# A change to a kernel

A Trainium2 kernel in raw Bass. Each change is traced through the code before it is run; then its result is given, and at the end why.

## The inputs

From the reference program:

~~~python
D_MODEL = 1024
BATCH = 1
SEQ = 256
DEPTH = 1
PLE_DIM = 256
EPS = 1e-6
SSD_HEADS = 16
SSD_HEAD_DIM = 64
SSD_INNER = SSD_HEADS * SSD_HEAD_DIM
SSD_GROUPS = 2
SSD_STATE = 64
SSD_CONV = 4
SSD_CHUNK = 128
SSD_CONV_CH = SSD_INNER + 2 * SSD_GROUPS * SSD_STATE
ATT_HEADS = 16
ATT_HEAD_DIM = 64
ATT_INNER = ATT_HEADS * ATT_HEAD_DIM
MOBA_BLOCK = 256
MOBA_TOPK = 3
MOBA_QCHUNK = 16
ROPE_THETA = 10000.0
IN_SPLITS = (SSD_INNER, SSD_CONV_CH, SSD_HEADS, ATT_INNER, ATT_INNER, ATT_INNER, D_MODEL, D_MODEL)
IN_WIDTH = 7440
N_GROUPS = 4
EXPERTS_PER_GROUP = 8
TOPK_IN_GROUP = 2
D_EXPERT = 256
CHUNK = 64
HEAD_SIZE = 64
D_RWKV = D_MODEL
N_RWKV_HEADS = D_RWKV // HEAD_SIZE
D_CONV = D_MODEL
CONV_WIDTH = 31
D_DECAY_LORA = 64
D_AAA_LORA = 64
D_GATE_LORA = 128
D_FF = 4 * D_MODEL
N_BRANCHES = 2
RMS_EPS = 1e-6
LN_EPS = 1e-5
GN_EPS = 64e-5
DECAY_OFFSET = 0.5
COL_RKV = 3 * D_RWKV
COL_GLU = 2 * D_CONV
COL_GATE = N_BRANCHES * D_MODEL
_drawn_inputs = setup_inputs
def setup_inputs(seed=0):
    out = dict(first_inputs(seed))
    for name, value in second_inputs(seed + 1).items():
        if name != "x":
            out[name + "_2"] = value
    return out
def setup_inputs(seed=0):
    import zlib
    import numpy as np
    out = dict(_drawn_inputs(seed))
    spreads = {}
    factors = {'b_router_group': 8.0,
     'b_router_expert': 3.037,
     'ple_norm_w': 5.988,
     'b_gate_2': 3.402,
     'aaa_a0_2': 4.016,
     'k_k_2': 47.617,
     'k_a_2': 3.591,
     'ln_x_g_2': 4.08,
     'ln_x_b_2': 8.0,
     'conv_b_2': 4.31,
     'conv_ln_g_2': 3.192,
     'conv_ln_b_2': 8.0,
     'norm_ff_g_2': 3.181}
    for name, (base, spread) in spreads.items():
        noise = np.random.default_rng([zlib.crc32(name.encode()), seed]).standard_normal(out[name].shape)
        drawn = base * np.exp(spread * noise) if base else spread * noise
        out[name] = __import__('jax').numpy.asarray(drawn.astype(out[name].dtype))
    for name, factor in factors.items():
        out[name] = (out[name] * factor).astype(out[name].dtype)
    return out
~~~

## The kernel

This version passes the check below. Parts that the changes do not touch are left out, as marked.

~~~python
import math
from contextlib import ExitStack
import numpy as np
import concourse.bass as bass
from concourse import mybir
F32 = mybir.dt.float32
F32R = mybir.dt.float32r
I32 = mybir.dt.int32
ALU = mybir.AluOpType
ACT = mybir.ActivationFunctionType
AX = mybir.AxisListType
ds = bass.ds
P = 128
SEQ = 256
NT = SEQ // P
D = 1024
KC = D // P
# ... lines 18 to 22 left out
TW = 512
QF = 2 * TW
RING = 4
MOE_RING = 12
PROJ_RING = 6
C_Z, C_XBC, C_DT, C_Q, C_K, C_V, C_GS, C_GA = 0, 1024, 2304, 2320, 3344, 4368, 5392, 6416
NH, DH = 16, 64
# ... lines 30 to 33 left out
Q_SSD = Q_IN + 4 * IN_T
Q_ATT = Q_SSD + 8
Q_OUT = Q_ATT + 8
Q_MOE = Q_OUT + 8
N_EXP = 32
DE = 256
Q_PLE = Q_MOE + 6 * N_EXP
# ... lines 41 to 53 left out
        at = sum(x.shape[1] for x in parts)
# ... lines 55 to 66 left out
        pick = ((i64[:, None] // m) % 2 == 1) & (i64[None, :] // m == i64[:, None] // m - 1)
# ... lines 68 to 84 left out
        self.eng, self.sem, self.base, self.n = eng, sem, 0, 0
    def mark(self, ins):
        ins.then_inc(self.sem, 1)
        self.n += 1
    def settle(self):
        self.eng.wait_ge(self.sem, self.base + self.n)
    def step(self, ins):
        self.mark(ins)
        self.settle()
# ... lines 94 to 100 left out
class Again:
    def __init__(self, sem, before):
        self.sem, self.before = sem, before
    def at(self, n):
        return self.sem, self.before + n
def wait_from(eng, sem, value):
    if not (isinstance(value, int) and value <= 0):
# ... lines 108 to 114 stand in the diff
_shown = [0] * MOE_RING
for _n in range(Q_END):
    _shown[slot(_n)] += 32 if Q_MOE <= _n < Q_PLE else 16
    RAW_DONE.append(_shown[slot(_n)])
    LOW_DONE.append(sum(split_by_vector(m) == split_by_vector(_n) for m in range(_n + 1)))
def at_turn(counts, n, i, per):
    if not per:
        return counts[n]
# ... lines 123 to 129 stand in the diff
    ctx = ExitStack()
    with ctx:
# ... lines 132 to 139 left out
        cols = sb("cols", [P, len(NORMS), KC])
        mul = sb("mul", [P, 3, KC])
        xres = sb("xres", [P, NT, D])
        t0h = sb("t0h", [P, KC, SEQ], F32R)
        t0l = sb("t0l", [P, KC, SEQ], F32R)
        t1h = sb("t1h", [P, 4, SEQ], F32R)
        t1l = sb("t1l", [P, 4, SEQ], F32R)
        proj_at = nc.sbuf_base
# ... lines 148 to 152 left out
        bank = [ctx.enter_context(nc.psum_tensor(f"bank{b}", [P, 512], F32)) for b in range(8)]
        def con(name):
            a, b = CONST[name]
            return const[:, a:b]
        ident = con("ident")
# ... lines 158 to 165 left out
        def rounded_over(base, name, at, *shape):
            return nc.alloc_sbuf_tensor_at(name, [P, *shape], F32R, offset=base + 4 * at)
# ... lines 168 to 182 left out
        dve_order = sem("dve_order")
# ... lines 184 to 191 left out
        def raw_event(n):
            s = slot(n)
            if s < PROJ_RING:
                return raw_full[s], 0
# ... lines 196 to 202 stand in the diff
        def load(sp, n, pairs, i=0, per=0):
            before = n - (MOE_RING if Q_MOE + RING <= n < Q_PLE else RING)
            if before >= 0:
                wait_low(sp, before, i, per)
            for dst, src in pairs:
                sp.dma_start(dst, src).then_inc(raw_event(n)[0], 16)
        def split_high(act, n, i=0, per=0, width=QF):
            s = n % RING
            full, loaded = raw_event(n)
            act.wait_ge(full, at_turn(RAW_DONE, n, i, per) + loaded)
            wait_from(act, quarter_done, n - RING + 1 + per * i)
            nc.scalar.activation(whi[:, s, 0:width], raw_of(n)[:, 0:width], ACT.Copy).then_inc(hi_ready, 1)
        def split_low(eng, n, i=0, per=0, width=QF):
            s = n % RING
            eng.wait_ge(hi_ready, n + 1 + per * i)
            ins = (nc.vector if split_by_vector(n) else nc.gpsimd).tensor_tensor(
                wlo[:, s, 0:width], raw_of(n)[:, 0:width], whi[:, s, 0:width].bitcast(F32), ALU.subtract)
            ins.then_inc(lo_by_dve if split_by_vector(n) else lo_by_pool, 1)
        def times(dst, hi, lo, wh, wl, first, last):
            nc.tensor.matmul(dst, hi, wh, start=first, stop=False)
            nc.tensor.matmul(dst, hi, wl, start=False, stop=False)
            return nc.tensor.matmul(dst, lo, wh, start=False, stop=last)
        def pair_view(buf, n, width):
            return buf[:, n % RING, 0:2 * width].rearrange("p (k n) -> p k n", k=2)
        def wide_quarter(pe, n, q, dst, hi, lo, width=TW, i=0, per=0, begun=False):
            wait_low(pe, n, i, per)
            wh, wl = pair_view(whi, n, width), pair_view(wlo, n, width)
            for t in range(NT):
                for kk in range(2):
                    k = 2 * q + kk
                    mm = times(dst[t][:, 0:width], hi[:, k, t * P:(t + 1) * P], lo[:, k, t * P:(t + 1) * P],
                               wh[:, kk, :], wl[:, kk, :], k == 0 and not begun, k == KC - 1)
            mm.then_inc(quarter_done, 1)
# ... lines 236 to 249 left out
        def square_product(pe, n, hi, lo, waits, turn=None):
            for s, v in waits:
                pe.wait_ge(s, v)
            for c in range(2):
                for q in range(4):
                    if turn is not None and c == 0:
                        pe.wait_ge(*turn.done(2 * q + 2))
                    wide_quarter(pe, n + 4 * c + q, q, bank[2 * c:2 * c + 2], hi, lo)
# ... lines 258 to 270 left out
            def done(self, chunks=KC):
                return self.low, self.chunks + chunks
            def part(self, k):
                return bank[4 + k // 2][:, (k % 2) * SEQ:(k % 2) * SEQ + SEQ]
            def pe(self, pe, waits, banks=range(KC // 2)):
                for s, v in waits:
                    pe.wait_ge(s, v)
                for b in banks:
                    for kk in range(2):
                        for t in range(NT):
                            at = kk * SEQ + t * P
                            tr = nc.tensor.transpose(bank[4 + b][:, at:at + P], self.src[:, t, (2 * b + kk) * P:(2 * b + kk + 1) * P],
                                                     ident)
                    tr.then_inc(self.turned, 1)
            def act(self, act, used, chunks=range(KC)):
                wait_from(act, quarter_done, used)
                for k in chunks:
                    if k % 2 == 0:
                        act.wait_ge(*self.written(k // 2 + 1))
                    scale = 1.0 if self.gain is None else self.gain[:, k:k + 1]
                    nc.scalar.activation(self.hi[:, k, :], self.part(k), ACT.Copy if self.gain is None else ACT.Identity,
                                         scale=scale).then_inc(self.high, 1)
# ... lines 293 to 303 left out
        def in_rows(v):
            return v.rearrange("p (f k) -> p f k", k=KC)
        def by_chunk(v):
            return v.rearrange("p (k f) -> p f k", k=KC)
        class RmsNorm:
# ... lines 309 to 318 left out
            def ready(self, tiles=NT):
                return self.normed, NT * self.scaled_before + tiles
            def act_table(self, act):
                nc.scalar.activation(early[:, self.before:self.before + 1],
                                     ident[:, 0:1] if self.before else early[:, 0:1], ACT.Sqrt)
            def act_squares(self, act, part, ready):
                f = slice(part * D // self.parts, (part + 1) * D // self.parts)
                for t in range(NT):
                    act.wait_ge(*ready(t))
                    at = NT * part + t
                    nc.scalar.activation(self.xn[:, t, f], self.src[:, t, f], ACT.Square,
                                         accum_out=self.stat[:, at:at + 1]).then_inc(self.squared, 1)
            def act_root(self, act):
                act.wait_ge(self.mean, self.before + 1)
                nc.scalar.activation(self.stat[:, 0:NT], self.stat[:, 0:NT], ACT.Sqrt).then_inc(self.root, 1)
            def act(self, act, ready):
                self.act_table(act)
                for part in range(self.parts):
                    self.act_squares(act, part, lambda t: ready(part, t))
                self.act_root(act)
            def dve(self, dve, order, gain=None):
                self.dve_factor(dve, order)
                for t in range(NT):
                    if gain is None:
                        ins = nc.vector.tensor_scalar(by_chunk(self.xn[:, t, :]), in_rows(self.src[:, t, :]),
                                                      self.stat[:, t:t + 1], None, ALU.mult)
                    else:
                        ins = nc.vector.scalar_tensor_tensor(out=self.src[:, t, :], in0=self.src[:, t, :],
                                                             scalar=self.stat[:, t:t + 1], in1=gain, op0=ALU.mult,
# ... lines 348 to 363 stand in the diff
        norm_a = RmsNorm(xres, xn, stat)
        turn_a = Turn(xn, gain("attn_norm_w"), t0h, t0l)
# ... lines 366 to 391 left out
        dA_ready, cum_done, cum_ready, dec_arg, dec_ready = (
            sem(s) for s in ("dA_ready", "cum_done", "cum_ready", "dec_arg", "dec_ready"))
# ... lines 394 to 419 left out
        att_merged = sem("att_merged")
        turn_m = Turn(merged, None, t0h, t0l)
        mixed = sem("mixed")
# ... lines 423 to 456 left out
        def pool_stream(pool):
            with pool.Fori(0, IN_T) as j:
                for q in range(4):
                    split_low(pool, q, j, 4, 2 * IN_TW)
            with pool.Fori(0, (Q_ATT + 4 - Q_SSD) // 4) as j:
# ... lines 462 to 468 stand in the diff
            with pool.Fori(0, (ahead - Q_PLE) // 4) as j:
                for q in range(4):
                    split_low(pool, Q_PLE + q, j, 4)
# ... lines 472 to 478 left out
        def pe_in(pe):
            pe.wait_ge(consts_loaded, 32)
            turn_a.pe(pe, [norm_a.ready()])
            pe.wait_ge(*turn_a.done())
# ... lines 483 to 539 left out
                mm = nc.tensor.matmul(bank[6][:, 32 * t + 16:32 * t + 32], con("ones"), dA[:, t, :],
                                      start=True, stop=True)
# ... lines 542 to 747 left out
        def act_squares(act):
            act.wait_ge(y_gated, NT)
            act.wait_ge(diag_done, 8)
            for t in range(NT):
                for g in range(2):
                    nc.scalar.activation(xdt[:, t, 512 * g:512 * g + 512], y[:, t, 512 * g:512 * g + 512], ACT.Square,
                                         accum_out=stat[:, 2 * t + g:2 * t + g + 1]).then_inc(y_squared, 1)
            act.wait_ge(y_mean, 1)
            nc.scalar.activation(stat[:, 0:4], stat[:, 0:4], ACT.Sqrt).then_inc(y_root, 1)
# ... lines 757 to 792 left out
        def rotate(eng, ops, order, i):
# ... lines 794 to 800 left out
            for x in range(2):
                for a, c in ((0, C_Q), (1, C_K)):
# ... lines 803 to 811 left out
                    last = ops.tensor_tensor(o2, o2, rtmp[1], ALU.add)
# ... lines 813 to 822 left out
        def dve_attention(dve, order):
# ... lines 824 to 844 left out
            for c in range(2):
                dve.wait_ge(quarter_done, Q_ATT + 4 * c + 4)
                for t in range(NT):
# ... lines 848 to 850 left out
                    nc.vector.tensor_tensor(o, o, g, ALU.add).then_inc(att_merged, 1)
            split_low(dve, Q_OUT + 3)
            turn_m.dve(dve)
# ... lines 854 to 859 stand in the diff
                    nc.vector.tensor_tensor(o, o, bank[2 * c + t][:, :], ALU.add).then_inc(mixed, 1)
        def act_attention(act):
            def copy_qk(i):
                for x in range(2):
                    act.wait_ge(qk_turned, 2 * i + x + 1)
                    nc.scalar.copy(qkT[x].rearrange("p a s -> p (a s)"), bank[6 + x][:, :]).then_inc(qk_copied, 1)
            def step(i, more=True):
                for z in range(4):
# ... lines 868 to 872 left out
                    nc.scalar.activation(sc[z][:, P:384], sc[z][:, P:384], ACT.Exp, bias=amax[:, z, 1:2],
                                         scale=DH ** -0.5, accum_out=asum[:, x, 1, h:h + 1]).then_inc(exped, 1)
                for z in range(4):
                    act.wait_ge(p_turned, 4 * i + z + 1)
                    nc.scalar.copy(pT[z], bank[2 + z][:, 0:384]).then_inc(p_copied, 1)
# ... lines 878 to 884 left out
            turn_att.act(act, Q_ATT)
            for q in range(4, 8):
                split_high(act, Q_ATT + q)
# ... lines 888 to 893 stand in the diff
            def turn_qk(i):
                for x in range(2):
                    pe.wait_ge(rot_ready, 2 * i + x + 1)
                    for a in range(2):
                        for t in range(NT):
                            tr = nc.tensor.transpose(bank[6 + x][:, (2 * a + t) * P:(2 * a + t + 1) * P],
                                                     rot[x][:, a, t, :], ident)
                    tr.then_inc(qk_turned, 1)
# ... lines 902 to 934 left out
            step(PAIRS // 2 - 1, more=False)
# ... lines 936 to 942 stand in the diff
            assert at + n <= NT * IN_W
            v = pw[:, at:at + n]
            if len(shape) == 1:
                return v
            names = "abcd"[:len(shape)]
            return v.rearrange(f"p ({' '.join(names)}) -> p {' '.join(names)}", **dict(zip(names, shape)))
        NG, EG = 4, 8
        JOBS = NG + 1
        xgf = lay(0, KC, P)
        pick = lay(1024, JOBS, NT, P)
        back = lay(2304, JOBS, NT, P)
        ysum = lay(3840, D)
        sg = [lay(4864 + DE * x, DE) for x in range(2)]
        hid = [lay(5376 + DE * x, DE) for x in range(2)]
        comb = lay(5888, JOBS, EG)
        rw = lay(5928, KC, 36)
        rbias = lay(6216, 36)
        logit = lay(6252, NT, 36)
        one_g, key_g = lay(6324, NT, NG), lay(6332, NT, NG)
        key = lay(6340, NT, JOBS)
        eg = lay(6350, NT, NG, EG)
        el, one1, one2, tmp8 = (lay(6414 + 16 * j, NT, EG) for j in range(4))
        ew = lay(6478, NT, EG)
# ... lines 966 to 971 stand in the diff
        zero = sb("zero", [P, P], F32R)
        emb = lay(6600, NT, DE)
        ple = lay(7112, NT, D)
        logit_t = carve(4096, SEQ)[0:36]
        emb_t = carve(4352, 2, SEQ)
        w_emb = lay(10184, 2, D)
        fnw = lay(9160, D)
        sgate = lay(10184, NT, D)
        emb_turned, emb_copied, ple_copied = (sem(s) for s in ("emb_turned", "emb_copied", "ple_copied"))
# ... lines 981 to 987 stand in the diff
        exp_arg, exp_done, group_ready, ranked, picked = (
# ... lines 989 to 994 stand in the diff
        ysum_ready, scattered, x_added = (sem(s) for s in ("ysum_ready", "scattered", "x_added"))
        flag_ready = sem("flag_ready")
        ov = {s: sem("over_" + s) for s in ("loaded", "up", "silu", "hid", "turned", "copied", "down", "summed",
# ... lines 998 to 1012 left out
        def sp_experts(sp):
# ... lines 1014 to 1022 left out
            sp.wait_ge(quarter_done, Q_OUT + 1)
            for J in range(NG):
                n = first_of(J)
                if J:
                    with sp.Fori(0, 3) as i:
                        for b in range(2):
                            block(EG * J + 2 * i + b, n + 6 * b, i, U)
                for e in (6, 7) if J else range(EG):
# ... lines 1031 to 1109 stand in the diff
                for t in range(NT):
                    mm = nc.tensor.matmul(bank[2][:, 16 + EG * j:16 + EG * (j + 1)], pick[:, j, t, :], ew[:, t, :],
# ... lines 1112 to 1163 stand in the diff
            order.step(nc.vector.tensor_tensor(r1[5], r1[5], r1[3], ALU.mult))
            order.mark(nc.vector.tensor_tensor(r1[6], r1[5], r1[4], ALU.mult))
# ... lines 1166 to 1189 stand in the diff
                    for t in range(NT):
                        mm = nc.tensor.matmul(bank[6 + b][:, kk * P:(kk + 1) * P],
                                              xn[:, t, (4 * b + kk) * P:(4 * b + kk + 1) * P],
# ... lines 1193 to 1195 left out
        def dve_gather(dve, J):
            g = gain("moe_norm_w")
            for b in range(2):
                dve.wait_ge(gathered, 2 * J + b + 1)
                nc.vector.tensor_tensor(xgf[:, 4 * b:4 * b + 4, :], bank[6 + b][:, :].rearrange("p (k s) -> p k s", k=4),
                                        g[:, 4 * b:4 * b + 4].unsqueeze(2).to_broadcast([P, 4, P]),
                                        ALU.mult).then_inc(xg_raw, 1)
        def act_gather(act, J, par):
            act.wait_ge(xg_raw, 2 * J + 2)
            nc.scalar.activation(t0h[:, :, par * P:(par + 1) * P], xgf, ACT.Copy).then_inc(xg_high, 1)
        def dve_gather_low(dve, J, par):
            dve.wait_ge(xg_high, J + 1)
            s = slice(par * P, (par + 1) * P)
            nc.vector.tensor_tensor(t0l[:, :, s], xgf, t0h[:, :, s].bitcast(F32), ALU.subtract).then_inc(xg_low, 1)
        def pe_experts(pe):
# ... lines 1211 to 1229 left out
            def down(n, c, E, e_par, u, per, first=False, last=False):
# ... lines 1231 to 1234 left out
                for h in range(2):
# ... lines 1236 to 1239 left out
                    mm = nc.tensor.matmul(bank[4 + h][:, :], hl, whi[:, s, f], start=False, stop=last,
                                          skip_group_check=True)
                mm.then_inc(quarter_done, 1)
            def block(J, E, b, m, i=0, per=0, first=False, last=False):
# ... lines 1244 to 1249 left out
                    m += 4
                if first and J:
# ... lines 1252 to 1260 stand in the diff
                if J:
                    pe_scatter(pe, J)
# ... lines 1263 to 1270 left out
                block(J, EG * J + 6, 0, n + 36)
                if J < NG - 1:
# ... lines 1273 to 1278 stand in the diff
            for z in range(4):
                t, h = z // 2, z % 2
# ... lines 1281 to 1290 left out
        def act_experts(act):
# ... lines 1292 to 1294 left out
            def high(E, e_par):
                act.wait_ge(hid_turned, E + 1)
                nc.scalar.activation(t1h[:, 2 * e_par:2 * e_par + 2, 0:P],
                                     bank[2][:, 0:2 * P].rearrange("p (c s) -> p c s", c=2),
                                     ACT.Copy).then_inc(hid_high, 1)
            def block(E, b, m, gate_quarter, i=0, per=0, gather=None):
# ... lines 1301 to 1308 left out
                if gather is not None:
                    act_gather(act, gather, gather % 2)
# ... lines 1311 to 1317 stand in the diff
                block(EG * J + 1, 1, n + 6, n + 3)
                with act.Fori(1, 3) as i:
# ... lines 1320 to 1323 left out
        def dve_experts(dve):
            def hidden(J, e, E, e_par):
                dve.wait_ge(silu_done, E + 1)
                w = comb[:, ds(J, 1), ds(e, 1)].rearrange("p a b -> p (a b)")
                nc.vector.scalar_tensor_tensor(out=hid[e_par], in0=bank[e_par][:, DE:2 * DE], scalar=w, in1=sg[e_par],
                                               op0=ALU.mult, op1=ALU.mult).then_inc(hid_ready, 1)
            def low(E, e_par):
                dve.wait_ge(hid_high, E + 1)
                nc.vector.tensor_tensor(t1l[:, 2 * e_par:2 * e_par + 2, 0:P],
# ... lines 1333 to 1339 stand in the diff
                    dve.wait_ge(x_added, 4 * J)
                for h in range(2):
                    nc.vector.tensor_copy(ysum[:, 512 * h:512 * h + 512], bank[4 + h][:, :]).then_inc(ysum_ready, 1)
            def block(J, e, b, m, i=0, per=0):
                E = EG * J + e
# ... lines 1345 to 1351 stand in the diff
                    if e == 0:
                        group_done(J - 1)
# ... lines 1354 to 1379 left out
        def sp_overflow(sp):
            with sp.If(overflowing(sp) == 1):
                sp.wait_ge(xg_low, JOBS)
# ... lines 1383 to 1385 left out
                with sp.Fori(0, EG) as e:
                    sp.wait_ge(ov["zeroed"], e + 1)
                    for j, name in enumerate(("w_exp_gate", "w_exp_up")):
                        v = A[name][0].rearrange("g e (p k) n -> p (g e) k n", k=KC)[:, ds(g * EG + e, 1), :, :]
                        sp.dma_start(over_gu[:, :, DE * j:DE * j + DE].unsqueeze(1), v).then_inc(ov["loaded"], 16)
                    v = A["w_exp_down"][0].rearrange("g e (p k) n -> p (g e) k n", k=2)[:, ds(g * EG + e, 1), :, :]
# ... lines 1392 to 1397 stand in the diff
                with pe.Fori(0, EG) as e:
                    pe.wait_ge(ov["loaded"], 48 * e + 48)
# ... lines 1400 to 1404 left out
                    pe.wait_ge(ov["hid"], e + 1)
                    for c in range(2):
                        tr = nc.tensor.transpose(bank[2][:, c * P:(c + 1) * P],
                                                 hid[0].rearrange("p (f c) -> p f c", c=2)[:, :, c], ident)
                    tr.then_inc(ov["turned"], 1)
# ... lines 1410 to 1415 left out
                pe.wait_ge(ov["zeroed"], EG + 1)
                for z in range(4):
                    t, h = z // 2, z % 2
# ... lines 1419 to 1424 stand in the diff
                    act.wait_ge(ov["up"], e + 1)
                    nc.scalar.activation(sg[0], bank[0][:, 0:DE], ACT.Silu).then_inc(ov["silu"], 1)
        def dve_overflow(dve):
            with dve.If(overflowing(dve) == 1):
# ... lines 1429 to 1431 left out
                nc.vector.memset(ysum, 0.0).then_inc(ov["zeroed"], 1)
                with dve.Fori(0, EG) as e:
                    dve.wait_ge(ov["silu"], e + 1)
                    nc.vector.scalar_tensor_tensor(out=hid[0], in0=bank[0][:, DE:2 * DE],
                                                   scalar=comb[:, NG, ds(e, 1)], in1=sg[0],
                                                   op0=ALU.mult, op1=ALU.mult).then_inc(ov["hid"], 1)
# ... lines 1438 to 1442 left out
                    nc.vector.tensor_tensor(ysum[:, 512:D], ysum[:, 512:D], bank[5][:, :], ALU.add).then_inc(ov["zeroed"], 1)
# ... lines 1444 to 1603 left out
                            nc.tensor.matmul(dst[t][:, :], con("ones")[0:1, :], gate_bias[:, f], start=True, stop=False)
# ... lines 1605 to 1927 left out
        HALF = [slice(64 * a, 64 * a + 64) for a in range(2)]
# ... lines 1929 to 2758 left out
        def _(sp):
# ... lines 2760 to 2765 left out
            for t in range(NT):
                sp.wait_ge(*scaled_left.at(t + 1))
                sp.wait_ge(*scaled_right.at(t + 1))
                sp.dma_start(out[t * P:(t + 1) * P, :], xres[:, t, :]).then_inc(out_done, 16)
# ... lines 2770 to 2774 left out
        def _(act):
# ... lines 2776 to 2779 left out
                split_high(act, Q_IN + q, width=2 * IN_TW)
            act.wait_ge(consts_loaded, 32)
# ... lines 2782 to 2788 stand in the diff
            act_ple(act)
# ... lines 2790 to 2835 left out
~~~

## The check

Each version is built for the chip and then run in the instruction-level simulator with its race detector on. The run must end, and the outputs must be finite and agree with the reference within bounds. A version can fail by a data race, a semaphore race, a deadlock, NaN or inf, wrong values, a read of memory that it has not written, or a refusal by the build. The simulator fills memory that was never written with NaN and refuses most reads of bytes that still belong to an earlier tile. The race detector takes semaphore waits and drains, with what follows from them, as order. Queue order serves between TensorE's matmuls and transposes, except in the row-tile case below; on another engine it does not order a compute instruction's write after an earlier compute instruction's read, whatever the distance. It also counts as data races, when nothing orders them, two engines on one PSUM bank and 32-partition quadrant, reads included; two matmuls from different row tiles of one tiling mode into one bank and quadrant; and two Pool instructions in which different Q7 cores both read or both write the same 16 partitions, the cores being counted from each operand's start partition. A wait on an engine's compute instruction covers its earlier compute instructions. Most reads of SBUF or PSUM bytes last written under another tensor's name are refused, padding included.

## Change 1, to the kernel above

~~~diff
--- before.py
+++ after.py
@@ -108,7 +108,7 @@
         eng.wait_ge(sem, value)
 JOB = 6 * 8
 def split_by_vector(n):
-    return Q_MOE - 2 <= n < Q_PLE or (Q_MOE - PROJ_RING <= n < Q_MOE and n % 2 == 1)
+    return Q_MOE + 4 <= n < Q_PLE or Q_MOE - 2 <= n < Q_MOE or (Q_MOE - PROJ_RING <= n < Q_MOE and n % 2 == 1)
 def slot(n):
     return (n - Q_MOE) % MOE_RING if Q_MOE <= n < Q_PLE else n % RING
 RAW_DONE, LOW_DONE = [], []
@@ -123,7 +123,7 @@
     span = JOB if per < JOB and JOB % per == 0 and n + JOB < Q_PLE and n >= Q_MOE - PROJ_RING else per
     return counts[n] + (counts[n + span] - counts[n]) * per // span * i
 BY_ROW = ["attn_norm_w", "moe_norm_w", "ple_norm_w", "norm_mix_g_2", "conv_ln_g_2", "conv_ln_b_2"]
-BY_CHUNK = ["ssd_norm_w", "norm_ff_g_2"]
+BY_CHUNK = ["ssd_norm_w", "norm_ff_g_2", "moe_norm_w"]
 NORMS = BY_ROW + BY_CHUNK
 TURNED = 50 + KC * len(BY_CHUNK)
 def build(nc, A, out):
@@ -196,7 +196,7 @@
             return ((x_loaded, 16), (consts_loaded, 32), (vec_loaded, N_VEC), (sin_done, 2), (cb_done, 1),
                     (x_split, 2 * NT))[s - PROJ_RING]
         def wait_low(eng, n, i=0, per=0):
-            if Q_MOE - 2 <= n < Q_PLE:
+            if Q_MOE + 4 <= n < Q_PLE:
                 eng.wait_ge(lo_by_dve, LOW_DONE[n] + per * i)
             else:
                 eng.wait_ge(lo_by_dve if split_by_vector(n) else lo_by_pool, at_turn(LOW_DONE, n, i, per))
@@ -348,16 +348,22 @@
                                                              op1=ALU.mult)
                     ins.then_inc(self.normed, 1)
             def dve_factor(self, dve, order):
+                self.dve_mean(dve, order)
+                self.dve_inverse(dve, order)
+            def dve_mean(self, dve, order):
                 dve.wait_ge(self.squared, self.all_squared)
                 if self.parts == 2:
                     order.step(nc.vector.tensor_tensor(self.stat[:, 0:NT], self.stat[:, 0:NT], self.stat[:, NT:2 * NT],
                                                        ALU.add))
                 nc.vector.tensor_scalar(self.stat[:, 0:NT], self.stat[:, 0:NT], 1.0 / D, EPS,
                                         ALU.mult, ALU.add).then_inc(self.mean, 1)
+            def dve_inverse(self, dve, order):
                 dve.wait_ge(self.root, self.before + 1)
                 order.step(nc.vector.reciprocal(self.stat[:, 0:NT], self.stat[:, 0:NT]))
         def gain(name):
             return cols[:, NORMS.index(name), :]
+        def chunk_gain(name):
+            return cols[:, len(BY_ROW) + BY_CHUNK.index(name), :]
         xn = carve(0, NT, D)
         stat = tiny(0, 8)
         early = tiny(346, 10)
@@ -462,7 +468,7 @@
                 for q in range(4):
                     split_low(pool, Q_SSD + q, j, 4)
             pool_rotations(pool)
-            for n in range(Q_ATT + 4, Q_MOE):
+            for n in range(Q_ATT + 4, Q_MOE + 4):
                 if not split_by_vector(n):
                     split_low(pool, n)
             ahead = Q_RWKV + RING
@@ -854,6 +860,14 @@
             for c in range(2):
                 for q in ((5,), (6, 7))[c]:
                     split_low(dve, Q_OUT + q)
+                if c:
+                    nc.vector.memset(zero[:, :].bitcast(F32), 0.0).then_inc(zeroed, 1)
+                    for b in range(2):
+                        nc.vector.memset(hid[b], 0.0).then_inc(hid_ready, 1)
+                    dve.wait_ge(hid_ready, 2)
+                    dve.wait_ge(rw_high, 1)
+                    nc.vector.tensor_tensor(rwl[:, :, :], rw, rwh[:, :, :].bitcast(F32), ALU.subtract).then_inc(rw_low, 1)
+                    turn_e.dve(dve, range(4))
                 dve.wait_ge(quarter_done, Q_OUT + 4 * c + 4)
                 for t in range(NT):
                     o = xres[:, t, c * TW:(c + 1) * TW]
@@ -888,6 +902,7 @@
             for q in range(4):
                 split_high(act, Q_OUT + q)
             turn_m.act(act, Q_OUT)
+            router_loads(act)
             for q in range(4, 8):
                 split_high(act, Q_OUT + q)
         def pe_attention(pe):
@@ -936,7 +951,13 @@
             turn_att.pe(pe, [(att_ready, PAIRS)])
             square_product(pe, Q_ATT, t0h, t0l, [], turn_att)
             turn_m.pe(pe, [(att_merged, 4)])
-            square_product(pe, Q_OUT, t0h, t0l, [(att_merged, 4)], turn_m)
+            for q in range(4):
+                pe.wait_ge(*turn_m.done(2 * q + 2))
+                wide_quarter(pe, Q_OUT + q, q, bank[0:2], t0h, t0l)
+            for q in range(4):
+                if q == 2:
+                    turn_e.pe(pe, [(mixed, 2)], (0, 1))
+                wide_quarter(pe, Q_OUT + 4 + q, q, bank[2:4], t0h, t0l)
         pw = proj[:, :, :].rearrange("p t n -> p (t n)")
         def lay(at, *shape):
             n = int(np.prod(shape))
@@ -966,6 +987,7 @@
         r1 = [lay(6494 + 2 * j, NT) for j in range(8)]
         cnt, over = lay(6510, NG), lay(6514, NG)
         flagf = lay(6518, 2)
+        key_e = lay(6520, NT, NG)
         flag = sb("flag", [P, 2], I32)
         rwh = sb("rwh", [P, KC, 36], F32R)
         rwl = sb("rwl", [P, KC, 36], F32R)
@@ -981,7 +1003,8 @@
         emb_loaded = Again(pos_loaded, 16)
         ple_done = Again(z_active, NT)
         norm_m = RmsNorm(xres, xn, stat, 2)
-        turn_e = Turn(xn, gain("moe_norm_w"), t0h, t0l)
+        eh, el_ = rounded_over(proj_at, "eh", 0, KC, SEQ), rounded_over(proj_at, "el", 2048, KC, SEQ)
+        turn_e = Turn(xres, chunk_gain("moe_norm_w"), eh, el_)
         router_loaded, zeroed = sem("router_loaded"), sem("zeroed")
         rw_high, rw_low, logits_done, logits_copied = (
             sem(s) for s in ("rw_high", "rw_low", "logits_done", "logits_copied"))
@@ -989,6 +1012,7 @@
             sem(s) for s in ("exp_arg", "exp_done", "group_ready", "ranked", "picked"))
         e2_arg, e2_done, weights_ready, combed, comb_ready, back_turned, back_ready = (
             sem(s) for s in ("e2_arg", "e2_done", "weights_ready", "combed", "comb_ready", "back_turned", "back_ready"))
+        half_high, half_low = Again(rw_high, 1), Again(rw_low, 1)
         gathered, xg_raw, xg_high, xg_low = (sem(s) for s in ("gathered", "xg_raw", "xg_high", "xg_low"))
         silu_done, hid_ready, hid_turned, hid_high, hid_low = (
             sem(s) for s in ("silu_done", "hid_ready", "hid_turned", "hid_high", "hid_low"))
@@ -1031,79 +1055,102 @@
                     block(EG * J + e, n + 6 * e)
         def router_loads(act):
             act.wait_ge(att_merged, 4)
-            v = A["w_router_group"][0].rearrange("(p k) n -> p k n", k=KC)
+            v = A["w_router_group"][0].rearrange("(k p) n -> p k n", k=KC)
             act.dma_start(rw[:, :, 0:NG], v).then_inc(router_loaded, 16)
-            v = A["w_router_expert"][0].rearrange("(p k) n -> p k n", k=KC)
+            v = A["w_router_expert"][0].rearrange("(k p) n -> p k n", k=KC)
             act.dma_start(rw[:, :, NG:36], v).then_inc(router_loaded, 16)
             act.dma_start(rbias[:, 0:NG], row(A["b_router_group"][0], NG)).then_inc(router_loaded, 16)
             act.dma_start(rbias[:, NG:36], row(A["b_router_expert"][0], 32)).then_inc(router_loaded, 16)
             act.dma_start(emb[:, :, :], A["p"][0, 0].rearrange("(t p) n -> p t n", p=P)).then_inc(emb_loaded.sem, 16)
             act.dma_start(w_emb, A["w_ple"][0].rearrange("(k p) n -> p k n", k=2)).then_inc(emb_loaded.sem, 16)
             act.dma_start(fnw, row(A["final_norm_w"], D)).then_inc(emb_loaded.sem, 16)
+        inverse_ready = Again(dec_arg, 1)
         def act_router(act):
             act.wait_ge(router_loaded, 64)
             nc.scalar.activation(rwh[:, :, :], rw, ACT.Copy).then_inc(rw_high, 1)
-            norm_m.act(act, lambda part, t: (mixed, NT * part + t + 1))
-            turn_e.act(act, Q_MOE)
-            for q in range(2):
+            turn_e.act(act, 0, range(4))
+            split_high(act, Q_MOE)
+            norm_m.act_table(act)
+            norm_m.act_squares(act, 0, lambda t: (mixed, t + 1))
+            for q in range(1, 3):
                 split_high(act, Q_MOE + q)
-            act.wait_ge(logits_done, 1)
-            nc.scalar.copy(logit_t, bank[2][0:36, 0:SEQ]).then_inc(logits_copied, 1)
-            for q in range(2, 4):
-                split_high(act, Q_MOE + q)
+            norm_m.act_squares(act, 1, lambda t: (mixed, NT + t + 1))
+            turn_e.act(act, 0, range(4, 6))
+            norm_m.act_root(act)
+            turn_e.act(act, 0, range(6, 8))
             act.wait_ge(emb_turned, 1)
             nc.scalar.copy(emb_t.rearrange("p k s -> p (k s)"), bank[4][:, :]).then_inc(emb_copied, 1)
-            def copy_ple(h):
-                for t in range(NT):
-                    act.wait_ge(*ple_done.at(2 * (1 - h) + t + 1))
-                    nc.scalar.copy(ple[:, t, 512 * h:512 * h + 512], bank[4 + 2 * h + t][:, :]).then_inc(ple_copied, 1)
+            act.wait_ge(logits_done, 1)
+            nc.scalar.copy(logit_t, bank[0][0:36, 0:SEQ]).then_inc(logits_copied, 1)
+            act.wait_ge(norm_m.squared, norm_m.all_squared)
+            act.wait_ge(inverse_ready.sem, inverse_ready.before + 1)
+            for t in range(NT):
+                nc.scalar.activation(by_chunk(xn[:, t, :]), in_rows(xres[:, t, :]), ACT.Copy,
+                                     scale=stat[:, t:t + 1]).then_inc(norm_m.normed, 1)
+            split_high(act, Q_MOE + 3)
             act.wait_ge(exp_arg, 1)
-            nc.scalar.activation(key_g, key_g, ACT.Exp).then_inc(exp_done, 1)
-            copy_ple(1)
+            nc.scalar.activation(key_e, key_e, ACT.Exp).then_inc(exp_done, 1)
+            act_ple_half(act, 0)
+            act_gather_half(act, 0)
+            act_gather_half(act, 1)
             act.wait_ge(e2_arg, 1)
             nc.scalar.activation(r1[4], r1[4], ACT.Exp).then_inc(e2_done, 1)
-            copy_ple(0)
+        def act_ple_half(act, h):
+            for t in range(NT):
+                act.wait_ge(*ple_done.at(2 * h + t + 1))
+                nc.scalar.copy(ple[:, t, 512 * h:512 * h + 512], bank[PLE_BANK[h][t]][:, :]).then_inc(ple_copied, 1)
+        def act_gather_half(act, b):
+            act.wait_ge(xg_raw, b + 1)
+            ready = half_high.sem if b == 0 else xg_high
+            nc.scalar.activation(t0h[:, 4 * b:4 * b + 4, 0:P], xgf[:, 4 * b:4 * b + 4, :], ACT.Copy).then_inc(ready, 1)
+        PLE_BANK = ((4, 5), (2, 1))
+        def pe_ple_unit(pe, h, t):
+            for k in range(2):
+                mm = nc.tensor.matmul(bank[PLE_BANK[h][t]][:, :], emb_t[:, k, t * P:(t + 1) * P],
+                                      w_emb[:, k, 512 * h:512 * h + 512], start=k == 0, stop=k == 1)
+            mm.then_inc(ple_done.sem, 1)
         def pe_router(pe):
-            def pe_ple_half(h):
-                pe.wait_ge(emb_copied, 1)
-                for t in range(NT):
-                    for k in range(2):
-                        mm = nc.tensor.matmul(bank[4 + 2 * h + t][:, :], emb_t[:, k, t * P:(t + 1) * P],
-                                              w_emb[:, k, 512 * h:512 * h + 512], start=k == 0, stop=k == 1)
-                    mm.then_inc(ple_done.sem, 1)
-            turn_e.pe(pe, [norm_m.ready(), (mixed, 4)])
+            def logits(chunks):
+                for k in chunks:
+                    pe.wait_ge(*turn_e.done(k + 1))
+                    mm = times(bank[0][0:36, 0:SEQ], rwh[:, k, :], rwl[:, k, :], eh[:, k, :], el_[:, k, :], k == 0,
+                               k == KC - 1)
+                return mm
             pe.wait_ge(rw_low, 1)
-            for k in range(KC):
-                pe.wait_ge(*turn_e.done(k + 1))
-                mm = times(bank[2][0:36, 0:SEQ], rwh[:, k, :], rwl[:, k, :], t0h[:, k, :], t0l[:, k, :], k == 0,
-                           k == KC - 1)
-            mm.then_inc(logits_done, 1)
-            pe.wait_ge(logits_copied, 1)
-            for t in range(NT):
-                tr = nc.tensor.transpose(bank[t][:, 0:36], logit_t[:, t * P:(t + 1) * P], ident[0:36, 0:36])
-            tr.then_inc(logits_done, 1)
+            logits(range(4))
+            turn_e.pe(pe, [(mixed, 4)], (2, 3))
             pe.wait_ge(*emb_loaded.at(48))
             for k in range(2):
                 for t in range(NT):
                     tr = nc.tensor.transpose(bank[4][:, k * SEQ + t * P:k * SEQ + (t + 1) * P],
                                              emb[:, t, k * P:(k + 1) * P], ident)
             tr.then_inc(emb_turned, 1)
-            pe_ple_half(1)
+            logits(range(4, KC)).then_inc(logits_done, 1)
+            pe.wait_ge(logits_copied, 1)
+            for t in range(NT):
+                tr = nc.tensor.transpose(bank[1][:, 64 * t:64 * t + 36], logit_t[:, t * P:(t + 1) * P], ident[0:36, 0:36])
+            tr.then_inc(logits_done, 1)
+            pe.wait_ge(emb_copied, 1)
+            pe_ple_unit(pe, 0, 0)
             pe.wait_ge(group_ready, 1)
-            nc.tensor.matmul(bank[2][:, 0:NG], con("strict"), one_g[:, 0, :], start=True, stop=True)
-            nc.tensor.matmul(bank[2][:, NG:2 * NG], con("strict"), one_g[:, 1, :], start=True, stop=False)
-            nc.tensor.matmul(bank[2][:, NG:2 * NG], con("ones"), one_g[:, 0, :], start=False, stop=True)
-            nc.tensor.matmul(bank[2][:, 2 * NG:3 * NG], con("ones"), one_g[:, 0, :], start=True, stop=False)
-            nc.tensor.matmul(bank[2][:, 2 * NG:3 * NG], con("ones"), one_g[:, 1, :], start=False, stop=True
-                             ).then_inc(ranked, 1)
-            pe_ple_half(0)
+            nc.tensor.matmul(bank[2][:, 0:2 * NG], con("strict"), one_g.rearrange("p t g -> p (t g)"), start=True, stop=False,
+                             skip_group_check=True)
+            nc.tensor.matmul(bank[2][:, NG:2 * NG], con("ones"), one_g[:, 0, :], start=False, stop=True,
+                             skip_group_check=True)
+            nc.tensor.matmul(bank[2][:, 2 * NG:4 * NG], con("ones"), one_g.rearrange("p t g -> p (t g)"), start=True,
+                             stop=True).then_inc(ranked, 1)
+            pe_ple_unit(pe, 0, 1)
             pe.wait_ge(picked, 1)
-            pe.wait_ge(ple_copied, 2)
+            for s, v in (norm_m.ready(), turn_e.done()):
+                pe.wait_ge(s, v)
             pe_gather(0)
+        BACK_AT = [(1, 0), (1, 256), (3, 0), (3, 256), (2, 256)]
+        def pe_back(pe):
+            pe.wait_ge(picked, 2)
             for j in range(JOBS):
+                b, at = BACK_AT[j]
                 for t in range(NT):
-                    at = (j % 2) * SEQ + t * P
-                    tr = nc.tensor.transpose(bank[(0, 1, 3)[j // 2]][:, at:at + P], pick[:, j, t, :], ident)
+                    tr = nc.tensor.transpose(bank[b][:, at + t * P:at + (t + 1) * P], pick[:, j, t, :], ident)
             tr.then_inc(back_turned, 1)
             pe.wait_ge(weights_ready, 1)
             for j in range(JOBS):
@@ -1112,52 +1159,66 @@
                                           start=t == 0, stop=t == NT - 1)
             mm.then_inc(combed, 1)
         def dve_router(dve, order):
-            dve.wait_ge(rw_high, 1)
-            nc.vector.tensor_tensor(rwl[:, :, :], rw, rwh[:, :, :].bitcast(F32), ALU.subtract).then_inc(rw_low, 1)
-            norm_m.dve(dve, order)
-            turn_e.dve(dve)
-            nc.vector.memset(zero[:, :].bitcast(F32), 0.0).then_inc(zeroed, 1)
-            for q in range(4):
-                split_low(dve, Q_MOE + q)
+            norm_m.dve_mean(dve, order)
+            turn_e.dve(dve, range(4, 8))
+            dve.wait_ge(norm_m.root, norm_m.before + 1)
+            nc.vector.reciprocal(stat[:, 0:NT], stat[:, 0:NT]).then_inc(inverse_ready.sem, 1)
+            dve.wait_ge(*inverse_ready.at(1))
             dve.wait_ge(logits_done, 2)
             for t in range(NT):
-                order.mark(nc.vector.tensor_tensor(logit[:, t, :], bank[t][:, 0:36], rbias, ALU.add))
+                order.mark(nc.vector.scalar_tensor_tensor(out=logit[:, t, :], in0=bank[1][:, 64 * t:64 * t + 36],
+                                                          scalar=stat[:, t:t + 1], in1=rbias, op0=ALU.mult, op1=ALU.add))
             order.settle()
             gl = logit[:, :, 0:NG]
             ex = logit[:, :, NG:36].rearrange("p t (g e) -> p t g e", g=NG)
             def wide(v, n):
                 return v.unsqueeze(2).to_broadcast([P, NT, n])
-            def first_max(hot, val, top, tmp, rev, n):
+            def first_max(hot, val, top, tmp, rev, n, ready=None):
                 order.step(nc.vector.tensor_reduce(top, val, AX.X, ALU.max))
                 order.step(nc.vector.tensor_tensor(tmp, val, wide(top, n), ALU.is_equal))
                 order.step(nc.vector.tensor_tensor(tmp, tmp, con(rev).unsqueeze(1).to_broadcast([P, NT, n]), ALU.mult))
                 order.step(nc.vector.tensor_reduce(r1[7], tmp, AX.X, ALU.max))
-                order.step(nc.vector.tensor_tensor(hot, tmp, wide(r1[7], n), ALU.is_equal))
-            first_max(one_g, gl, r1[0], key_g, "rev4", NG)
-            nc.vector.tensor_tensor(key_g, gl, wide(r1[0], NG), ALU.subtract).then_inc(exp_arg, 1)
+                ins = nc.vector.tensor_tensor(hot, tmp, wide(r1[7], n), ALU.is_equal)
+                if ready is None:
+                    order.step(ins)
+                else:
+                    ins.then_inc(ready, 1)
+                    dve.wait_ge(ready, 1)
+            first_max(one_g, gl, r1[0], key_g, "rev4", NG, group_ready)
+            nc.vector.tensor_tensor(key_e, gl, wide(r1[0], NG), ALU.subtract).then_inc(exp_arg, 1)
             order.step(nc.vector.tensor_tensor(eg, ex, one_g.unsqueeze(3).to_broadcast([P, NT, NG, EG]), ALU.mult))
-            nc.vector.tensor_reduce(el, eg.rearrange("p t g e -> p t e g"), AX.X, ALU.add).then_inc(group_ready, 1)
-            dve.wait_ge(group_ready, 1)
+            order.step(nc.vector.tensor_reduce(el, eg.rearrange("p t g e -> p t e g"), AX.X, ALU.add))
             first_max(one1, el, r1[1], tmp8, "rev8", EG)
-            order.step(nc.vector.scalar_tensor_tensor(out=el, in0=one1, scalar=-3e38, in1=el, op0=ALU.mult, op1=ALU.add))
-            first_max(one2, el, r1[2], tmp8, "rev8", EG)
-            nc.vector.tensor_tensor(r1[4], r1[2], r1[1], ALU.subtract).then_inc(e2_arg, 1)
             dve.wait_ge(ranked, 1)
-            dve.wait_ge(exp_done, 1)
-            order.step(nc.vector.tensor_reduce(r1[3], key_g, AX.X, ALU.add))
-            order.mark(nc.vector.reciprocal(r1[3], r1[3]))
-            order.mark(nc.vector.tensor_copy(cnt, bank[2][:, 2 * NG:3 * NG]))
             order.step(nc.vector.scalar_tensor_tensor(out=key_g, in0=bank[2][:, 0:2 * NG].rearrange("p (t g) -> p t g", t=NT),
                                                       scalar=1.0, in1=one_g, op0=ALU.add, op1=ALU.mult))
             order.mark(nc.vector.tensor_reduce(key[:, :, NG], key_g, AX.X, ALU.add))
             order.step(nc.vector.tensor_scalar(key[:, :, 0:NG], key_g, 1.0, None, ALU.subtract))
+            dve.wait_ge(*turn_e.done())
+            def picks(jobs):
+                for j in jobs:
+                    for t in range(NT):
+                        ins = nc.vector.tensor_scalar(pick[:, j, t, :], con("slot"), key[:, t, j:j + 1], None, ALU.is_equal)
+                        if (j, t) != (jobs[-1], NT - 1):
+                            order.mark(ins)
+                ins.then_inc(picked, 1)
+            picks((0,))
+            order.mark(nc.vector.tensor_reduce(cnt, bank[2][:, 2 * NG:4 * NG].rearrange("p (t g) -> p g t", t=NT), AX.X,
+                                               ALU.add))
             order.step(nc.vector.tensor_scalar(key[:, :, NG], key[:, :, NG], float(P + 1), None, ALU.subtract))
-            for j in range(JOBS):
-                for t in range(NT):
-                    ins = nc.vector.tensor_scalar(pick[:, j, t, :], con("slot"), key[:, t, j:j + 1], None, ALU.is_equal)
-                    if (j, t) != (JOBS - 1, NT - 1):
-                        order.mark(ins)
-            ins.then_inc(picked, 1)
+            picks((1, 2, 3, 4))
+            dve_gather(dve, 0)
+            for b in range(2):
+                s = slice(4 * b, 4 * b + 4)
+                dve.wait_ge(*half_high.at(1)) if b == 0 else dve.wait_ge(xg_high, 1)
+                nc.vector.tensor_tensor(t0l[:, s, 0:P], xgf[:, s, :], t0h[:, s, 0:P].bitcast(F32), ALU.subtract
+                                        ).then_inc(half_low.sem if b == 0 else xg_low, 1)
+            order.step(nc.vector.scalar_tensor_tensor(out=el, in0=one1, scalar=-3e38, in1=el, op0=ALU.mult, op1=ALU.add))
+            first_max(one2, el, r1[2], tmp8, "rev8", EG)
+            nc.vector.tensor_tensor(r1[4], r1[2], r1[1], ALU.subtract).then_inc(e2_arg, 1)
+            dve.wait_ge(exp_done, 1)
+            order.step(nc.vector.tensor_reduce(r1[3], key_e, AX.X, ALU.add))
+            order.mark(nc.vector.reciprocal(r1[3], r1[3]))
             dve.wait_ge(e2_done, 1)
             order.step(nc.vector.tensor_scalar(r1[5], r1[4], 1.0, None, ALU.add))
             order.step(nc.vector.reciprocal(r1[5], r1[5]))
@@ -1166,24 +1227,23 @@
             order.step(nc.vector.tensor_tensor(ew, one1, wide(r1[5], EG), ALU.mult))
             order.step(nc.vector.tensor_tensor(tmp8, one2, wide(r1[6], EG), ALU.mult))
             nc.vector.tensor_tensor(ew, ew, tmp8, ALU.add).then_inc(weights_ready, 1)
+            dve.wait_ge(back_turned, 1)
+            for j in range(0, JOBS, 2):
+                n = min(2, JOBS - j)
+                b, at = BACK_AT[j]
+                order.mark(nc.vector.tensor_copy(back[:, j:j + n].rearrange("p j t s -> p (j t s)"),
+                                                 bank[b][:, at:at + n * SEQ]))
+            nc.vector.tensor_copy(logit[:, 0, 0:1], cnt[:, 0:1]).then_inc(back_ready, 1)
             order.step(nc.vector.tensor_scalar(over, cnt, P + 0.5, None, ALU.is_gt))
             order.mark(nc.vector.tensor_reduce(flagf[:, 0:1], over, AX.X, ALU.max))
             order.step(nc.vector.tensor_scalar(cnt, con("rev4"), -1.0, float(NG), ALU.mult, ALU.add))
             order.step(nc.vector.tensor_tensor(cnt, cnt, over, ALU.mult))
             order.step(nc.vector.tensor_reduce(flagf[:, 1:2], cnt, AX.X, ALU.add))
             nc.vector.tensor_copy(flag[:, :], flagf).then_inc(flag_ready, 1)
-            dve_gather(dve, 0)
-            dve.wait_ge(back_turned, 1)
-            for j in range(0, JOBS, 2):
-                n = min(2, JOBS - j)
-                order.mark(nc.vector.tensor_copy(back[:, j:j + n].rearrange("p j t s -> p (j t s)"),
-                                                 bank[(0, 1, 3)[j // 2]][:, 0:n * SEQ]))
-            nc.vector.tensor_copy(logit[:, 0, 0:1], flagf[:, 0:1]).then_inc(back_ready, 1)
+            split_low(dve, Q_MOE + 4)
             dve.wait_ge(combed, 1)
             nc.vector.tensor_copy(comb.rearrange("p j e -> p (j e)"), bank[2][:, 16:16 + EG * JOBS]).then_inc(comb_ready, 1)
-            for b in range(2):
-                nc.vector.memset(hid[b], 0.0).then_inc(hid_ready, 1)
-            dve.wait_ge(hid_ready, 2)
+            dve.wait_ge(comb_ready, 1)
         def pe_gather(J):
             for b in range(2):
                 for kk in range(4):
@@ -1252,9 +1312,14 @@
                     pe.wait_ge(ysum_ready, 2 * J)
                 for c in range(2):
                     down(m + c, c, E, b, i, per, first and c == 0, last and c == 1)
+            pe.wait_ge(*half_low.at(1))
+            for q in range(2):
+                gate_up(Q_MOE + q, q, 0, 0, 0, 0, 0)
+            pe_back(pe)
             pe.wait_ge(xg_low, 1)
-            for q in range(4):
+            for q in range(2, 4):
                 gate_up(Q_MOE + q, q, 0, 0, 0, 0, 0)
+            pe.wait_ge(back_ready, 1)
             for J in range(NG):
                 n = first_of(J)
                 block(J, EG * J, 0, n, first=True)
@@ -1273,6 +1338,8 @@
                     pe.wait_ge(xg_low, J + 2)
                 block(J, EG * J + 7, 1, n + 42, last=True)
             pe_scatter(pe, NG)
+            for t in range(NT):
+                pe_ple_unit(pe, 1, t)
         def pe_scatter(pe, J):
             pe.wait_ge(ysum_ready, 2 * J)
             pe.wait_ge(xg_raw, 2 * min(J + 1, NG))
@@ -1311,7 +1378,6 @@
                 high(E, b)
                 for c in range(2):
                     split_high(act, m + c, i, per)
-            act_gather(act, 0, 0)
             for J in range(NG):
                 n = first_of(J)
                 block(EG * J, 0, n, n - 3 if J else n - 1)
@@ -1333,7 +1399,6 @@
                                         bank[2][:, 0:2 * P].rearrange("p (c s) -> p c s", c=2),
                                         t1h[:, 2 * e_par:2 * e_par + 2, 0:P].bitcast(F32),
                                         ALU.subtract).then_inc(hid_low, 1)
-            dve_gather_low(dve, 0, 0)
             def group_done(J):
                 dve.wait_ge(quarter_done, first_of(J) + JOB - (4 if J == NG - 1 else 0))
                 if J:
@@ -1345,7 +1410,7 @@
                 more = not (isinstance(E, int) and E == N_EXP - 1)
                 hidden(J, e, E, b)
                 if more:
-                    for q in range(4):
+                    for q in range(1 if isinstance(E, int) and E == 0 else 0, 4):
                         split_low(dve, m + q, i, per)
                     m += 4
                 if isinstance(e, int) and J:
@@ -1392,6 +1457,7 @@
                     sp.dma_start(over_d.unsqueeze(1), v).then_inc(ov["loaded"], 16)
         def pe_overflow(pe):
             with pe.If(overflowing(pe) == 1):
+                pe.wait_ge(ple_copied, 4)
                 pe.wait_ge(x_added, 4 * NG)
                 pe_gather(NG)
                 pe.wait_ge(xg_low, JOBS)
@@ -1419,6 +1485,7 @@
                     nc.tensor.matmul(bank[(3, 6, 7, 1)[z]][:, :], back[:, NG, t, :], ysum[:, 512 * h:512 * h + 512],
                                      start=True, stop=True).then_inc(ov["scattered"], 1)
         def act_overflow(act):
+            act_ple_half(act, 1)
             with act.If(overflowing(act) == 1):
                 act_gather(act, NG, 0)
                 with act.Fori(0, EG) as e:
@@ -2782,7 +2849,6 @@
             turn_a.act(act, 0)
             act_in(act)
             act_attention(act)
-            router_loads(act)
             act_router(act)
             act_experts(act)
             act_overflow(act)
~~~

### Trace

1. Hunks in order.
 - `split_by_vector`, `wait_low`, pool range: low parts of Q_MOE..Q_MOE+3 go from DVE to Pool (`lo_by_pool`).
 - `BY_CHUNK`: second, chunk-ordered copy of moe_norm_w; `cols` grows by 32 bytes.
 - `dve_factor` split in two; `chunk_gain` added.
 - `dve_attention`: memsets of `zero` and `hid`, `rwl`, and `turn_e.dve(range(4))` move in.
 - `act_attention`: `router_loads` moves in. `pe_attention`: `turn_e.pe` banks 4, 5 between Q_OUT quarters.
 - `key_e` at 6520; `eh`, `el_` over proj bytes; `turn_e` now turns `xres`; `half_high`, `half_low`, `inverse_ready`.
 - Router on ACT, PE and DVE rewritten: logits in bank 0, their turns in bank 1, ranks in bank 2, PLE in banks 4, 5 and later 2, 1; `BACK_AT` puts turned picks in banks 1, 3 and 2.
 - Experts: gate quarters around `pe_back`; gather 0 moved; PLE half 1 at the end; overflow waits `ple_copied` 4.

2. Low-part counts. Q_OUT is Q_MOE-8. DVE takes Q_OUT+3, 5, 6, 7; Pool takes 0, 1, 2, 4 and now Q_MOE..Q_MOE+3. `LOW_DONE` is computed from the same function. From Q_MOE+4 every quarter is DVE's, so `LOW_DONE[n] + per * i` holds. DVE does Q_MOE+4 in the router and starts at q=1 when E is 0, so it is done once. Closed by `range(1 if isinstance(E, int) and E == 0 else 0, 4)`.

3. Does the moved DVE wait `rw_high` 1 make a cycle? DVE first issues lows 6 and 7. PE does Q_OUT+4, +5, waits `mixed` 2 (given in c=0), then turns banks 4, 5. ACT's `split_high` Q_OUT+4..7 needs quarter_done up to Q_OUT+4, which is met; it then copies `rwh`. ACT's chunks 0..3 need only PE's turns. `split_high(Q_MOE)` needs quarter_done Q_OUT+5 and Q_MOE+2 needs Q_OUT+7; PE gives both with lows 6 and 7 already issued. No cycle.

4. Layout of the logits. Chunk k turned from `xres[:, t, k*P:(k+1)*P]` puts column k*128+p on partition p; the router weights are now "(k p)" and the gain is the chunk copy. The norm factor is applied afterwards by `scalar=stat[:, t:t + 1]`, before the bias. The algebra agrees. The gather still uses `xn` in the permuted "(p k)" order with the row gain. The values agree.

5. Overlay of `eh` (0..2047) and `el_` (2048..4095) on xgf, pick, back and the start of ysum. ACT writes `eh` after `turn_m.act` and `att_merged` 4, so readers of proj are over. Picks write 1024..2303 after `logits_done` 2 and `turn_e.done()`. All reads of `eh`/`el_` by PE precede. `back` is written later still. `key_e` ends at 6528, below emb at 6600. The `hid` memset on DVE follows `turn_m.dve`, which waits on ACT after PE after `att_merged`, so DVE's own older reads are covered. Closed.

6. Reused semaphores. `rw_high` gets 1 then 2, both by ACT in order; `rw_low` 1 then 2 by DVE. `xg_high` and `xg_low` still reach 1 for gather 0. The old total of `dec_arg` is in left-out lines, so the base 1 cannot be checked.

7. Banks 0, 4 to 7. Logits in bank 0 start after `mixed` 2 and the low of `rw`. Emb turns into bank 4 follow `turn_e.done(4)`. PLE unit (0,0) follows `emb_copied`. `turn_e.pe` on banks 6, 7 follows `turn_m`; `pe_gather(0)` follows `turn_e.done()`. `gate_up` into bank 0 follows `logits_copied`. Closed.

8. Banks 1 and 2 until the picks. Bank 1 holds the turned logits at 0..35 and 64..99; DVE reads them before `group_ready`. Bank 2 holds ranks at 0..15: `ranked` gates DVE, and its last read, `cnt`, is settled by the following `order.step`, before `picks((1, 2, 3, 4))` raises `picked` to 2. `pe_back` begins with `pe.wait_ge(picked, 2)`. These reads are ordered before the new writes.

9. `pe_back` trip by trip. j=0: bank 1, 0..255. j=1: bank 1, 256..511. j=2, 3: bank 3. j=4: `(2, 256)`, bank 2, columns 256..511. Then `back_turned` 1, then `pe.wait_ge(weights_ready, 1)`, then ten matmuls into `bank[2][:, 16 + EG * j:16 + EG * (j + 1)]`, columns 16..55, and `combed`.

10. The DVE side: `nc.vector.tensor_tensor(ew, ew, tmp8, ALU.add).then_inc(weights_ready, 1)`, then `dve.wait_ge(back_turned, 1)`, then copies j=0 (bank 1, 512 columns), j=2 (bank 3, 512), j=4 (n=1, bank 2, columns 256..511), then `back_ready`. Does anything hold the comb matmuls until the j=4 copy has read bank 2? PE's only wait between is `weights_ready`, raised before that copy is even issued. `back_ready` is waited by PE only after gate quarters 2 and 3, after `pe_back` has returned. Does anything hold the copy until the matmuls end? `combed` is waited after the copies. Neither direction is ordered.

11. Is the pair a conflict, given disjoint columns 16..55 and 256..511? The Trainium skill's PSUM page says a TensorE write and a VectorE read on one bank and 32-partition quadrant collide whether they touch the same bytes or disjoint columns. Both cover all 128 partitions, so all four quadrants clash. The removed layout used banks 0, 1 and 3 for the turned picks, apart from comb's bank 2. The overlap in time is also likely: both queues are released by `weights_ready` when the transposes have already ended, DVE copying two banks first while PE runs ten small matmuls; the detector judges by order in any case.

12. `split_low(dve, Q_MOE + 4)` needs ACT's high part, which needs only quarter_done Q_MOE+1; PE gives it before `pe_back`. ACT's silu, if first, needs gates 0..3, which need no later DVE step. No deadlock.

13. End of the experts: `pe_ple_unit(pe, 1, t)` writes banks 2 and 1 straight after `pe_scatter(pe, NG)`. The scatter's banks in the normal path are left out; the overflow path uses bank 1 as its fourth. If the normal path does the same, bank 1 is also overwritten before DVE adds it. Not decidable here, and later than step 10.

14. Weighing. No build refusal or cycle showed up, and values agree in the algebra. The missing order between the comb matmuls and DVE's copy of turned job 4, both on bank 2, holds on every schedule, and it comes first. The forecast is a data race, reported as a PSUM bank conflict.

Verdict before the run: it fails with a data race (chance of passing: 5 in 100).

### Result

The version failed with a data race.

~~~text
PsumBankConflict: PSUM bank conflict (core 0): DVE READ(bank2) and the earlier PE WRITE(bank2) both use PSUM bank 2, partitions 0-31, and nothing orders them: the earlier instruction is PE instruction #1447 and engine DVE is only synchronized with PE instructions through #1437.
Prior Instruction I-8213 :  PE Matmult out=[dt.float32@bank2_set+48:[[512, 128], [1, 8]]] in=[dt.float32@proj_set+6486:[[14880, 128], [1, 8]], dt.float32@proj_set+2176:[[14880, 128], [1, 128]]] start_tensor_calc=False stop_tensor_calc=True tile_size=(128, 128) tile_position=(0, 0)  update:S[combed]++1
Current Instruction I-4480 : DVE TensorCopy out=[dt.float32@proj_set+3328:[[14880, 128], [1, 256]]] in=[dt.float32@bank2_set+256:[[512, 128], [1, 256]]]  update:S[dve_order]++1
~~~

## Trying a fix

Steps 9 to 11 found it: PE #1447 is the `combed` matmul on columns 48..55 (+48), the DVE `TensorCopy` at +256 reads turned job 4. `back_ready` follows that read and, unlike `combed` before the copies, costs no reordering, so PE should wait for it.

~~~diff
--- before.py
+++ after.py
@@ -1154,4 +1154,5 @@
             tr.then_inc(back_turned, 1)
             pe.wait_ge(weights_ready, 1)
+            pe.wait_ge(back_ready, 1)
             for j in range(JOBS):
                 for t in range(NT):
~~~

`back_ready` is raised by a DVE instruction after all three copies, so bank 2 is read before any comb matmul writes it. DVE reaches it with only `back_turned`, already raised by PE, and waits for `combed` later, so no cycle appears. No count or space changes. What remains is a fault hidden behind this one, chiefly the late PLE units on banks 2 and 1 after the scatter, and their inputs' lifetime. Chance of passing: 77 in 100.

The patched version passed the check.

The pass confirms that a wait for `back_ready` closes the bank 2 pair and adds no cycle; the patched version was not run on a chip. The patch cures the fault. It gives up the overlap of DVE's copies with the comb matmuls and with gate quarters 2 and 3, and leaves the later `back_ready` wait redundant. A DVE wait for `combed` before the job 4 copy would also order the pair, and it too would reorder no instruction, so the contrast that the try draws with `combed` is wrong.

## Why change 1 failed

The check and the Trainium skill's PSUM page count bank and 32-partition quadrant, so disjoint columns protect nothing. Before the change the turned picks stood in banks 0, 1 and 3, apart from the comb products in bank 2.

A chip could be harmed too: the PSUM page measures PSUM_COLLISION and wrong read data for such overlaps. Whether the two overlap in time on a given run was not tried.

The trace in hindsight. The forecast was right. Step 10 decided it, by testing both directions between the comb matmuls and the copy of job 4; step 11 supplied the bank rule. The statement in step 11 that overlap in time is likely is a guess at timing, which the verdict did not need. Its ground is also wrong in one point: `weights_ready` releases only PE, since DVE raises it and then waits for `back_turned`. Steps 6 and 13 rested on left-out lines: the old total of `dec_arg`, and the scatter's banks before PLE half 1. The patched version keeps both places unchanged and passed, so the check found no fault in either.

To carry over. When a change moves a PSUM result to spare columns of a bank, list every access to that bank by each engine, reads included, and require an order between any two from different engines that touch the same 32-partition quadrant, even where the columns are disjoint.
